# A change to a kernel

A Trainium2 kernel in Tile for eight cores. Each change is traced through the code before it is run; then its result is given, and at the end why.

## The inputs

From the reference program:

~~~python
D_MODEL = 1024
BATCH = 1
SEQ = 1024
DEPTH = 1
N_META = 16
CHUNK = 128
META_PAD = CHUNK - N_META
RET_HEADS = 4
RET_DK = 128
RET_DV = 256
ATT_HEADS = 8
ATT_GROUPS = 2
ATT_HD = 128
WINDOW = 128
ROPE_THETA = 10000.0
EPS = 1e-6
NEG_INF = -1e30
RET_QK = RET_HEADS * RET_DK
RET_V = RET_HEADS * RET_DV
ATT_Q = ATT_HEADS * ATT_HD
ATT_KV = ATT_GROUPS * ATT_HD
IN_SPLIT = (RET_QK, RET_QK, RET_V, RET_V, ATT_Q, ATT_KV, ATT_KV, ATT_Q, D_MODEL, D_MODEL)
D_IN = 2 * RET_QK + 2 * RET_V + 2 * ATT_Q + 2 * ATT_KV + 2 * D_MODEL
kernel_name = "hybrid_retention_swa_encoder_block"
_drawn_inputs = setup_float32
def setup_float32(seed: int = 0) -> dict:
    key = jax.random.key(0)
    ks = jax.random.split(key, 12)
    f32 = jnp.float32
    nrm = jax.random.normal
    base_decay = jnp.log(2.0 ** (5.0 + jnp.arange(RET_HEADS, dtype=f32)) - 1.0)
    return {
        "x": nrm(ks[0], (BATCH, SEQ, D_MODEL), f32),
        "meta_tokens": nrm(ks[1], (N_META, D_MODEL), f32),
        "pre_norm_w": 1.0 + 0.02 * nrm(ks[2], (DEPTH, D_MODEL), f32),
        "w_in": nrm(ks[3], (DEPTH, D_MODEL, D_IN), f32) * D_MODEL ** -0.5,
        "ret_decay_fwd": base_decay[None] + 0.1 * nrm(ks[4], (DEPTH, RET_HEADS), f32),
        "ret_decay_bwd": base_decay[None] + 0.1 * nrm(ks[5], (DEPTH, RET_HEADS), f32),
        "ret_norm_w": 1.0 + 0.02 * nrm(ks[6], (DEPTH, RET_V), f32),
        "w_ret_branch": nrm(ks[7], (DEPTH, RET_V, D_MODEL), f32) * RET_V ** -0.5,
        "attn_sink": 0.5 * nrm(ks[8], (DEPTH, ATT_HEADS), f32),
        "w_attn_branch": nrm(ks[9], (DEPTH, ATT_Q, D_MODEL), f32) * ATT_Q ** -0.5,
        "w_out": nrm(ks[10], (DEPTH, D_MODEL, D_MODEL), f32) * D_MODEL ** -0.5,
        "post_norm_w": 1.0 + 0.02 * nrm(ks[11], (DEPTH, D_MODEL), f32),
    }
def setup_float32(seed=0):
    import zlib
    import numpy as np
    out = dict(_drawn_inputs(seed))
    spreads = {}
    factors = {}
    for name, (base, spread) in spreads.items():
        noise = np.random.default_rng([zlib.crc32(name.encode()), seed]).standard_normal(out[name].shape)
        drawn = base * np.exp(spread * noise) if base else spread * noise
        out[name] = __import__('jax').numpy.asarray(drawn.astype(out[name].dtype))
    for name, factor in factors.items():
        out[name] = (out[name] * factor).astype(out[name].dtype)
    return out
def setup_inputs():
    return {k: jnp.asarray(v).astype(jnp.bfloat16) for k, v in setup_float32(0).items()}
~~~

## The kernel

This version passes the check below. Parts that the changes do not touch are left out, as marked.

~~~python
import math
import ml_dtypes
import numpy as np
import concourse.bass as bass
import concourse.tile as tile
from concourse import mybir
from concourse.libnrt import (
    PhysicalAddress,
    get_dma_mask_from_physical,
    logical_to_physical_core_id,
)
F32 = mybir.dt.float32
# ... lines 13 to 17 left out
P = 128
D = 1024
NK = 8
EPS = 1e-6
# ... lines 22 to 44 stand in the diff
    i = np.arange(P)[:, None]
    prev = np.where(j >= i, 0.0, neg)
    nxt = np.where(j <= i, 0.0, neg)
    out = np.full((2, P, 3, 2 * P), neg, np.float32)
    for t in range(2):
        for v in range(3):
            if not (v == 0 and t == 0):
                out[t, :, v, 0:P] = prev
            if not (v == 2 and t == 1):
# ... lines 54 to 75 stand in the diff
    meta = ins["meta_tokens"]
    w_in = ins["w_in"][0]
    w_rb = ins["w_ret_branch"][0]
    w_ab = ins["w_attn_branch"][0]
    w_o = ins["w_out"][0]
# ... lines 81 to 83 left out
    colc_d = nc.inline_tensor(_col_consts(), name="c_col")
    ident_d = nc.inline_tensor(np.eye(P).astype(ml_dtypes.bfloat16), name="c_ident")
    def wview(w, col, n):
        return w[:, bass.ds(col, n)].rearrange("(k p) n -> p k n", p=P)
    def wslice(w, col, n):
        return w[:, col:col + n].rearrange("(k p) n -> p k n", p=P)
    with (
        tc.sbuf_pool(name="per", bufs=1) as per,
        tc.sbuf_pool(name="big", bufs=1) as big,
        tc.sbuf_pool(name="wk", bufs=2) as wk,
        tc.psum_pool(name="ps", bufs=1) as ps,
        tc.manual_schedule(engines={ENG.PE, ENG.SP, ENG.Activation, ENG.DVE, ENG.Pool}),
    ):
        wg1 = big.tile([P, NK, 512], BF16, name="wg1", offset=0)
        wg2 = big.tile([P, NK, 512], BF16, name="wg2", offset=8192)
        wo = [big.tile([P, NK, 512], BF16, name=f"wo{q}", offset=8192 * q) for q in range(2)]
        wg3 = big.tile([P, NK, 512], BF16, name="wg3", offset=16384)
        yr = big.tile([P, 8, P], F32, name="yr", offset=16384)
        ya = big.tile([P, 8, P], F32, name="ya", offset=16384 + 4096)
        wrb = [big.tile([P, NK, 512], BF16, name=f"wrb{q}", offset=24576 + 8192 * q) for q in range(2)]
        row1 = big.tile([P, 512], F32, name="row1", offset=24576)
        delta = big.tile([P, 896], F32, name="delta", offset=24576 + 2048)
# ... lines 106 to 118 stand in the diff
        bias_m = per.tile([P, 2, 3, 257], BF16, name="bias_m")
        fin = [per.tile([P, D], BF16, name=f"fin{r}") for r in range(7)]
# ... lines 121 to 159 stand in the diff
            nc.gpsimd.memset(fac[:, j:j + 1], v)
        lnscale = per.tile([P, 1], F32, name="lnscale")
        nc.gpsimd.memset(lnscale[:], math.log(SCALE))
        mhalf = per.tile([P, 1], F32, name="mhalf")
        nc.gpsimd.memset(mhalf[:], -0.5)
        for f in fin[6:]:
            nc.gpsimd.memset(f[:], 0.0)
        for f in fin[:6]:
# ... lines 168 to 190 stand in the diff
            nc.scalar.activation(ssc[:, 4:6], colc[:, 4:6], AF.Exp, bias=lnscale[:], scale=lgf)
            nc.gpsimd.tensor_scalar_mul(ssc[:, 4:6], ssc[:, 4:6], colc[:, 6:7])
        def consts_d():
            nc.vector.tensor_scalar_mul(dneg[:], delta[:], nlgb)
            nc.vector.scalar_tensor_tensor(delta[:], delta[:], lgf, dneg[:], ALU.mult, ALU.min)
        def consts_g():
            for a in range(2):
                nc.gpsimd.tensor_copy(bias_m[:, a, :, 0:1], sinkb[:, a:a + 1].unsqueeze(1).to_broadcast([P, 3, 1]))
        def consts_e():
            nc.scalar.activation(dtab[:], delta[:], AF.Exp, bias=lnscale[:])
# ... lines 201 to 208 stand in the diff
            nc.gpsimd.tensor_scalar_add(ap, ap, eps)
            nc.gpsimd.tensor_tensor(ap, ap, mhalf[0:n, :], ALU.pow)
        def prep_sq(i):
            junk = wk.tile([P, D], BF16, name="junk", tag="J", bufs=1)
            n = 16 if i == META else P
            nc.scalar.activation(junk[0:n, :], xt[i][0:n, :], AF.Square, scale=1.0 / 32, accum_out=ssq[0:n, i:i + 1])
            powh(ssq[0:n, i:i + 1], EPS, n)
            nc.gpsimd.tensor_tensor(rs[0:n, i, :], ssq[0:n, i:i + 1].to_broadcast([n, 5]), fac[0:n, :], ALU.mult)
        def prep_t(i):
            n = 16 if i == META else P
            src = xt[i]
            if i == MINE:
                src = xt[0]
                nc.vector.tensor_scalar_mul(src[:], xt[i][:], r_(i, 0))
            tp = ps.tile([P, NK, P], BF16, name="tp", tag="tp", bufs=2)
# ... lines 224 to 236 stand in the diff
            b = wk.tile([P, 256], F32, name="rb", tag="C", bufs=3)
            av = a[0:pn, 0:n * 128]
            cos = rope[0:pn, i, 0:64].unsqueeze(1)
            sn = rope[0:pn, i, 64:128].unsqueeze(1)
            sv = src.rearrange("p (n f) -> p n f", f=64)
            s4 = src.rearrange("p (n two f) -> p n two f", two=2, f=64)
            b4 = b[0:pn, 0:n * 128].rearrange("p (n two f) -> p n two f", two=2, f=64)
            nc.vector.scalar_tensor_tensor(av.rearrange("p (n f) -> p n f", f=64), sv, sc, cos.to_broadcast([pn, 2 * n, 64]), ALU.mult, ALU.mult)
            nc.vector.scalar_tensor_tensor(b4[:, :, 0, :], s4[:, :, 1, :], nsc, sn.to_broadcast([pn, n, 64]), ALU.mult, ALU.mult)
# ... lines 246 to 259 stand in the diff
        kms = per.tile([16, 2, P], BF16, name="kms")
        def arms():
            for arm in tc.SwitchCoreId([ENG.Pool], n=256):
                base = arm.logical - arm.logical % 8
                rank = arm.logical % 8
                def to(r, arm=arm, base=base):
                    phys = logical_to_physical_core_id(base + r, arm.node_id_4, trn_type="TRN2")
                    pa = PhysicalAddress.from_phys(phys, node_id=arm.node_id_4)
                    mask = get_dma_mask_from_physical(arm.pa.phys, phys)
                    return dict(pid=pa.pnc, routing_id=pa.rid, dma_engine_mask=mask)
                yield rank, to
# ... lines 271 to 280 stand in the diff
            def g1v_e(i):
                nc.scalar.activation(vr[i][:], vps[i][:, 0:256], AF.Copy, scale=r_(i, 0))
            def g1k(i):
                pt = proj(i, wg1, 256, 512)
# ... lines 285 to 297 stand in the diff
                    nc.tensor.transpose(tp[:, j, :], krot[c][:, j * P:(j + 1) * P], ident[:])
                nc.scalar.copy(kqT[:, c, :, :], tp[:, 0:2, :])
            def states():
                ep = ps.tile([P, 512], F32, name="ep", tag="pj", bufs=4)
                for c in range(4):
                    nc.tensor.matmul(ep[:, 0:256], ksend[c][:], vr[c][:], start=(c == 0), stop=False)
                nc.tensor.matmul(ep[:, 0:256], kms[:, 0, :], vr[META][0:16, :], start=False, stop=True)
                nc.scalar.copy(e_src[:], ep[:, 0:256])
                for rank, to in arms():
                    cc.remote_dma(e_recv[:], e_src[:], remote_sem=s_e, **to(rank ^ 4))
                cc.wait_inc(s_e, 8, acquire=[e_recv[:]])
                mp = ps.tile([P, 512], F32, name="mp", tag="pj", bufs=4)
                nc.tensor.matmul(mp[:, 0:256], kms[:, 1, :], vr[META][0:16, :], start=True, stop=True)
# ... lines 311 to 339 stand in the diff
                th = wk.tile([P, 512], F32, name="th", tag="A")
                nc.scalar.activation(th[:], pt[:], AF.Tanh, scale=r_(c, 4))
                gth[c] = (th, pt)
            def g3_e(c):
                th, pt = gth[c]
                nc.vector.scalar_tensor_tensor(gact[c][:], th[:], 1.0, pt[:], ALU.add, ALU.mult)
                nc.vector.scalar_tensor_tensor(gact[c][:, 0:256], gact[c][:, 0:256], r_(c, 4), nw[:], ALU.mult, ALU.mult)
# ... lines 347 to 351 left out
            def r_scores(j):
                sp = ps.tile([P, 512], F32, name="sp", tag="sc", bufs=2)
                nc.tensor.matmul(sp[:], kqT[:, j, 0, :], kqT[:, :, 1, :], start=True, stop=True)
                nc.vector.tensor_tensor(am[j][:], sp[:], dtab[:, 384 - 128 * j:896 - 128 * j], ALU.mult)
            def q_scale():
                nc.gpsimd.tensor_tensor(q1T[:], kqT[:, :, 1, :], tab1[:].rearrange("p (c t) -> p c t", c=4), ALU.mult)
                nc.gpsimd.tensor_tensor(q2T[:], kqT[:, :, 1, :], tab2[:].rearrange("p (c t) -> p c t", c=4), ALU.mult)
            obs = {}
            def r_out(c):
                op = ps.tile([P, 512], F32, name="op", tag="pj", bufs=4)
# ... lines 362 to 371 left out
            def r_norm(c):
                op, mv = obs[c]
                on = wk.tile([P, 256], F32, name="on", tag="B", bufs=3)
                nc.vector.tensor_scalar(on[:], op[:, 0:256], mv[:, 0:1], mv[:, 1:2], ALU.subtract, ALU.mult)
                ob = wk.tile([P, 256], BF16, name="ob", tag="ob")
                nc.gpsimd.tensor_tensor(ob[:], on[:], gact[c][:, 0:256], ALU.mult)
                obs[c] = ob
            def o_transpose(src, dst):
                tp = ps.tile([P, NK, P], BF16, name="tpo", tag="tp", bufs=2)
                for j in range(2):
                    nc.tensor.transpose(tp[:, j, :], src[:, j * P:(j + 1) * P], ident[:])
                nc.scalar.copy(dst[:], tp[:, 0:2, :])
            def r_tr(c):
                o_transpose(obs[c], orT[c])
            def r_send():
                for rank, to in arms():
                    for c in range(4):
                        cc.remote_dma(or_recv[:, rank % 4, :, :], orT[c][:], remote_sem=s_or, **to(rank // 4 * 4 + c))
                cc.wait_inc(s_or, 64, acquire=[or_recv[:]])
            dens, pbs, pTs, oas = {}, {}, {}, {}
            def a_scores(c):
                v = 0 if c == 0 else (2 if c == 3 else 1)
                den = wk.tile([P, 2], F32, name="den")
                ngm = wk.tile([P, 2], F32, name="ngm")
                pb = wk.tile([P, 2, 640], BF16, name="pb")
# ... lines 397 to 404 stand in the diff
                dens[c], pbs[c] = den, pb
            def p_transpose(c):
                pb = pbs[c]
                tp = ps.tile([P, NK, P], BF16, name="tpp", tag="tp", bufs=2)
                for a in range(2):
                    for j in range(3):
                        nc.tensor.transpose(tp[:, a * 3 + j, :], pb[:, a, 128 + j * P:128 + (j + 1) * P], ident[:])
                    nc.tensor.transpose(tp[0:16, 6 + a, :], pb[:, a, 512:528], ident[:])
                pT = wk.tile([P, NK, P], BF16, name="pT", tag="A")
                nc.vector.tensor_copy(pT[:, 0:3, :], tp[:, 0:3, :])
                nc.scalar.copy(pT[:, 3:6, :], tp[:, 3:6, :])
                nc.scalar.copy(pT[0:16, 6:8, :], tp[0:16, 6:8, :])
                pTs[c] = pT
            def pv(c):
                pT, den = pTs[c], dens[c]
                rd = wk.tile([P, 2], F32, name="rd")
                nc.vector.reciprocal(rd[:], den[:])
# ... lines 422 to 428 stand in the diff
                    nc.tensor.matmul(op[:, a * P:(a + 1) * P], pT[0:16, 6 + a, :], va[META][0:16, :], start=False, stop=True)
                for a in range(2):
                    nc.vector.scalar_tensor_tensor(oa[:, a * P:(a + 1) * P], op[:, a * P:(a + 1) * P], rd[:, a:a + 1], gact[c][:, 256 + a * P:256 + (a + 1) * P], ALU.mult, ALU.mult)
                oas[c] = oa
            def a_tr(c):
                o_transpose(oas[c], oaT[c])
            def a_send():
                for rank, to in arms():
                    for c in range(4):
                        cc.remote_dma(oa_recv[:, rank % 4, :, :], oaT[c][:], remote_sem=s_oa, **to(rank // 4 * 4 + c))
                cc.wait_inc(s_oa, 64, acquire=[oa_recv[:]])
            tg = per.tile([P, 16, P], BF16, name="tg")
            gps = {}
            def gate(q, lo=0, hi=4):
                if lo == 0:
                    gps[q] = ps.tile([P, 4, P], F32, name="pg", tag="pj", bufs=4)
                pt = gps[q]
                for m in range(lo, hi):
                    for k in range(NK):
                        nc.tensor.matmul(pt[:, m, :], wgate[q][:, k, m * P:(m + 1) * P], xT[MINE][:, k, :], start=(k == 0), stop=(k == NK - 1))
                if hi == 4:
                    nc.scalar.activation(tg[:, q * 4:(q + 1) * 4, :], pt[:], AF.Tanh, scale=0.5)
            mix = xT[1]
            def branch(w, q, recv, dst, goff):
                pt = ps.tile([P, 4, P], F32, name="py", tag="pj", bufs=4)
                for m in range(4):
                    for k in range(NK):
                        nc.tensor.matmul(pt[:, m, :], w[q][:, k, m * P:(m + 1) * P], recv[:, k // 2, k % 2, :], start=(k == 0), stop=(k == NK - 1))
# ... lines 457 to 506 stand in the diff
            a_transpose(1)
            va_e(2)
            r_scores(1)
            g2(3)
# ... lines 511 to 569 stand in the diff
            gate(3, 2, 4)
            for q in range(2):
                branch(wrb, q, or_recv, yr, 0)
# ... lines 573 to 605 stand in the diff
~~~

## The check

Each version is built for the chip and then run in the instruction-level simulator with its race detector on. The run must end, and the outputs must be finite and agree with the reference within bounds. A version can fail by a data race, a semaphore race, a deadlock, NaN or inf, wrong values, a read of memory that it has not written, or a refusal by the build. The simulator fills memory that was never written with NaN and refuses most reads of bytes that still belong to an earlier tile. Tile gives a tile its slot at its first write; tiles of one tag take their slots in the order in which the code first writes them, while other ready work may be reordered; a deadlock over slots is found when the kernel is built.

## Change 1, to the kernel above

~~~diff
--- before.py
+++ after.py
@@ -22,23 +22,28 @@
 SCALE = 128 ** -0.5
 O_RQ, O_RK, O_RV, O_RG = 0, 512, 1024, 2048
 O_AQ, O_AK, O_AV, O_AG, O_GATE = 3072, 4096, 4352, 4608, 5632
-HALO, META, MINE = 4, 5, 6
+META, MINE = 4, 5
 KW = 401
 def input_shard_spec():
-    return {}
+    head = (None, ("core_b", "hbm"))
+    return {
+        "x": (None, ("core_a",), None),
+        "ret_decay_fwd": head,
+        "ret_decay_bwd": head,
+        "ret_norm_w": head,
+        "attn_sink": head,
+    }
 def _rope_table():
     inv = 10000.0 ** (-np.arange(64, dtype=np.float64) * 2.0 / 128)
     ang = np.arange(1040, dtype=np.float64)[:, None] * inv[None, :]
     full = np.concatenate([np.cos(ang), np.sin(ang)], axis=1).astype(np.float32)
-    out = np.zeros((2, P, 6, P), np.float32)
+    out = np.zeros((2, P, 5, P), np.float32)
     for t in range(2):
         for c in range(4):
             s = 16 + t * 512 + c * P
             out[t, :, c] = full[s:s + P]
-        s = 16 + 512 - 128 * t
-        out[t, :, HALO] = full[s:s + P]
         out[t, :16, META] = full[:16]
-    return out.reshape(2 * P, 6 * P)
+    return out.reshape(2 * P, 5 * P)
 def _mask_table():
     neg = -1e30
     j = np.arange(P)[None, :]
@@ -54,22 +59,20 @@
                 out[t, :, v, P:2 * P] = nxt
     return out.reshape(2 * P, 3 * 2 * P).astype(ml_dtypes.bfloat16)
 def _col_consts():
-    out = np.zeros((8, P, 56), np.float32)
+    out = np.zeros((2, P, 18), np.float32)
     p = np.arange(P)
-    for r in range(8):
-        t, h = r // 4, r % 4
-        f, g = 8 + h, 8 + 4 + h
+    for t in range(2):
         for c in range(4):
-            out[r, :, c] = (511 - (128 * c + p)) if t == 0 else (128 * c + p)
-        out[r, :16, 4] = 527 - p[:16]
-        out[r, :16, 5] = 15 - p[:16]
-        out[r, :, 6] = 1 - t
-        out[r, :, f] = 1.0
-        out[r, :, 8 + g] = -1.0
-        out[r, :, 16 + (g if t else f)] = 1.0
-        out[r, :, 24 + (f if t else g)] = 2 * t - 1
-        out[r, :, 32 + g] = 513.0 * (1 - t)
-    return out.reshape(8 * P, 56)
+            out[t, :, c] = (511 - (128 * c + p)) if t == 0 else (128 * c + p)
+        out[t, :16, 4] = 527 - p[:16]
+        out[t, :16, 5] = 15 - p[:16]
+        out[t, :, 6] = 1 - t
+        out[t, :, 8 + 0] = 1.0
+        out[t, :, 8 + 3] = -1.0
+        out[t, :, 8 + 4 + t] = 1.0
+        out[t, :, 8 + 6 + (1 - t)] = 2 * t - 1
+        out[t, :, 8 + 8 + 1] = 513.0 * (1 - t)
+    return out.reshape(2 * P, 18)
 def kernel(tc, ins, outs):
     nc = tc.nc
     x = ins["x"][0]
@@ -106,13 +109,17 @@
         dneg = big.tile([P, 896], F32, name="dneg", offset=24576 + 2048 + 3584)
         wgate = [per.tile([P, NK, 512], BF16, name=f"wgate{q}") for q in range(4)]
         wab = [per.tile([P, NK, 512], BF16, name=f"wab{q}") for q in range(2)]
-        xt = [per.tile([P, D], BF16, name=f"xt{i}") for i in range(7)]
-        xT = [per.tile([P, NK, P], BF16, name=f"xT{i}") for i in range(7)]
-        rope = per.tile([P, 6, P], F32, name="rope")
-        colc = per.tile([P, 56], F32, name="colc")
+        xt = [per.tile([P, D], BF16, name=f"xt{i}") for i in range(6)]
+        xT = [per.tile([P, NK, P], BF16, name=f"xT{i}") for i in range(6)]
+        rope = per.tile([P, 5, P], F32, name="rope")
+        colc = per.tile([P, 18], F32, name="colc")
         ident = per.tile([P, P], BF16, name="ident")
-        prew = per.tile([P, NK], BF16, name="prew")
-        dec8 = per.tile([P, 8], BF16, name="dec8")
+        prew = per.tile([P, NK], F32, name="prew")
+        dec2 = per.tile([P, 2], BF16, name="dec2")
+        prew_r = per.tile([NK, P], BF16, name="prew_r")
+        warm = per.tile([P, 512], BF16, name="warm")
+        ak_halo = per.tile([P, P], BF16, name="ak_halo")
+        va_halo = per.tile([P, P], BF16, name="va_halo")
         sinkb = per.tile([P, 2], BF16, name="sinkb")
         nw = per.tile([P, 256], BF16, name="nw")
         postw = per.tile([P, D], BF16, name="postw")
@@ -121,39 +128,42 @@
         e_recv = per.tile([P, 256], BF16, name="e_recv")
         or_recv = per.tile([P, 4, 2, P], BF16, name="or_recv")
         oa_recv = per.tile([P, 4, 2, P], BF16, name="oa_recv")
-        nc.scalar.dma_start(out=dec8[:, 0:4], in_=ins["ret_decay_fwd"][0:1, :].partition_broadcast(P))
-        nc.scalar.dma_start(out=dec8[:, 4:8], in_=ins["ret_decay_bwd"][0:1, :].partition_broadcast(P))
+        nc.vector.memset(warm[:], 0.0)
         nc.scalar.dma_start(out=ident[:], in_=ident_d[:, :])
+        nc.scalar.dma_start(out=prew_r[:], in_=ins["pre_norm_w"][0].rearrange("(k p) -> k p", p=P))
         nc.scalar.dma_start(out=xt[META][0:16, :], in_=meta[:, :])
-        nc.scalar.dma_start(out=prew[:], in_=ins["pre_norm_w"][0].rearrange("(k p) -> p k", p=P))
+        nc.scalar.dma_start(out=dec2[:, 0:1], in_=ins["ret_decay_fwd"][0:1, :].partition_broadcast(P))
+        nc.scalar.dma_start(out=dec2[:, 1:2], in_=ins["ret_decay_bwd"][0:1, :].partition_broadcast(P))
+        def load_x(c):
+            nc.sync.dma_start(out=xt[c][:], in_=x[c * P:(c + 1) * P, :])
+        def load_w(tiles, w, lo):
+            for q, tile_ in enumerate(tiles):
+                for j in range(4):
+                    nc.sync.dma_start(out=tile_[:, 2 * j:2 * j + 2, :], in_=wslice(w, lo + q * 512, 512)[:, 2 * j:2 * j + 2, :])
+        load_x(0)
+        load_x(1)
         pid = nc.sync.partition_id()
+        h = nc.sync.snap(pid % 4)
         t = nc.sync.snap(pid // 4)
-        h = nc.sync.snap(pid % 4)
         hg = nc.sync.snap(h // 2)
-        def load_x(c):
-            nc.sync.dma_start(out=xt[c][:], in_=x[bass.ds(t * 512 + c * 128, 128), :])
-        load_x(0)
         nc.sync.dma_start(out=wg1[:, :, 0:256], in_=wview(w_in, h * 256 + O_RV, 256))
-        load_x(1)
-        nc.sync.dma_start(out=colc[:], in_=colc_d[bass.ds(pid * P, P), :])
         load_x(2)
         nc.sync.dma_start(out=wg1[:, :, 256:384], in_=wview(w_in, h * 128 + O_RK, 128))
         nc.sync.dma_start(out=wg1[:, :, 384:512], in_=wview(w_in, h * 128 + O_RQ, 128))
+        nc.sync.dma_start(out=colc[:], in_=colc_d[bass.ds(t * P, P), :])
+        load_x(3)
         nc.sync.dma_start(out=rope[:].rearrange("p a b -> p (a b)"), in_=rope_d[bass.ds(t * P, P), :])
-        load_x(3)
-        nc.sync.dma_start(out=wg2[:, :, 256:512], in_=wview(w_in, h * 256 + O_AQ, 256))
         nc.sync.dma_start(out=wg2[:, :, 0:128], in_=wview(w_in, hg * 128 + O_AK, 128))
         nc.sync.dma_start(out=wg2[:, :, 128:256], in_=wview(w_in, hg * 128 + O_AV, 128))
-        nc.sync.dma_start(out=xt[HALO][:], in_=x[bass.ds(t * (-128) + 512, 128), :])
+        nc.sync.dma_start(out=wg2[:, :, 256:512], in_=wview(w_in, h * 256 + O_AQ, 256))
+        nc.sync.dma_start(out=xt[MINE][:], in_=x[bass.ds(h * 128, 128), :])
         nc.sync.dma_start(out=wg3[:, :, 0:256], in_=wview(w_in, h * 256 + O_RG, 256))
         nc.sync.dma_start(out=wg3[:, :, 256:512], in_=wview(w_in, h * 256 + O_AG, 256))
-        nc.sync.dma_start(out=sinkb[:], in_=ins["attn_sink"][0:1, bass.ds(h * 2, 2)].partition_broadcast(P))
-        nc.sync.dma_start(out=nw[:], in_=ins["ret_norm_w"][0:1, bass.ds(h * 256, 256)].partition_broadcast(P))
+        nc.sync.dma_start(out=sinkb[:], in_=ins["attn_sink"][0:1, :].partition_broadcast(P))
+        nc.sync.dma_start(out=nw[:], in_=ins["ret_norm_w"][0:1, :].partition_broadcast(P))
         for a in range(2):
             nc.sync.dma_start(out=bias_m[:, a, :, 1:257], in_=mask_d[bass.ds(t * P, P), :].rearrange("p (v k) -> p v k", v=3))
-        nc.sync.dma_start(out=xt[MINE][:], in_=x[bass.ds(pid * 128, 128), :])
-        for q in range(4):
-            nc.sync.dma_start(out=wgate[q][:], in_=wslice(w_in, O_GATE + q * 512, 512))
+        load_w(wgate, w_in, O_GATE)
         nc.sync.dma_start(out=postw[:], in_=ins["post_norm_w"][0:1, :].partition_broadcast(P))
         fac = per.tile([P, 5], F32, name="fac")
         for j, v in enumerate((1.0, -1.0, SCALE, -SCALE, 0.5)):
@@ -168,23 +178,23 @@
             nc.vector.memset(f[:], 0.0)
         nc.gpsimd.iota(delta[:], pattern=[[1, 896]], base=-384, channel_multiplier=-1, allow_small_or_imprecise_dtypes=True)
         nc.gpsimd.iota(row1[:], pattern=[[1, 512]], base=1, channel_multiplier=0, allow_small_or_imprecise_dtypes=True)
-        tabs = per.tile([P, 8], F32, name="tabs")
-        lg8 = per.tile([P, 8], F32, name="lg8")
-        lgsel = per.tile([P, 6, 8], F32, name="lgsel")
-        sm = per.tile([P, 6], F32, name="sm")
+        tabs = per.tile([P, 2], F32, name="tabs")
+        lg2d = per.tile([P, 2], F32, name="lg2d")
+        lgsel = per.tile([P, 5, 2], F32, name="lgsel")
+        sm = per.tile([P, 5], F32, name="sm")
         lgf, nlgb, lgs, lg2s, lg2b = (sm[:, j:j + 1] for j in range(5))
         ssc = per.tile([P, 6], F32, name="ssc")
         dtab = per.tile([P, 896], F32, name="dtab")
         tab1 = per.tile([P, 512], BF16, name="tab1")
         tab2 = per.tile([P, 512], BF16, name="tab2")
         def consts_a():
-            nc.scalar.activation(tabs[:], dec8[:], AF.Abs)
+            nc.scalar.activation(tabs[:], dec2[:], AF.Abs)
             nc.scalar.activation(tabs[:], tabs[:], AF.Exp, scale=-1.0)
         def consts_ln():
             nc.scalar.activation(tabs[:], tabs[:], AF.Ln, bias=1.0)
         def consts_b():
-            nc.vector.scalar_tensor_tensor(lg8[:], dec8[:], 0.0, tabs[:], ALU.min, ALU.subtract)
-            nc.vector.tensor_tensor(lgsel[:], lg8[:].unsqueeze(1).to_broadcast([P, 6, 8]), colc[:, 8:56].rearrange("p (a b) -> p a b", a=6), ALU.mult)
+            nc.vector.scalar_tensor_tensor(lg2d[:], dec2[:], 0.0, tabs[:], ALU.min, ALU.subtract)
+            nc.vector.tensor_tensor(lgsel[:], lg2d[:].unsqueeze(1).to_broadcast([P, 5, 2]), colc[:, 8:18].rearrange("p (a b) -> p a b", a=5), ALU.mult)
             nc.vector.tensor_reduce(sm[:], lgsel[:], AX.X, ALU.add)
         def consts_c():
             nc.scalar.activation(ssc[:, 0:4], colc[:, 0:4], AF.Exp, bias=lnscale[:], scale=lgs)
@@ -201,8 +211,8 @@
         def consts_f():
             nc.scalar.activation(tab1[:], row1[:], AF.Exp, scale=lgf)
             nc.scalar.activation(tab2[:], row1[:], AF.Exp, scale=lg2s, bias=lg2b)
-        rs = per.tile([P, 7, 5], F32, name="rs")
-        ssq = per.tile([P, 7], F32, name="ssq")
+        rs = per.tile([P, 6, 5], F32, name="rs")
+        ssq = per.tile([P, 6], F32, name="ssq")
         def r_(i, j):
             return rs[:, i, j:j + 1]
         def powh(ap, eps, n=P):
@@ -224,13 +234,15 @@
             for k in range(NK):
                 nc.tensor.transpose(tp[:, k, 0:n], src[0:n, k * P:(k + 1) * P], ident[0:n, 0:n])
             nc.vector.tensor_tensor(xT[i][:, :, 0:n], tp[:, :, 0:n], prew[:].unsqueeze(2).to_broadcast([P, NK, n]), ALU.mult)
-        def proj(i, w, lo, hi, pt=None):
-            n = 16 if i == META else P
-            if pt is None:
-                pt = ps.tile([P, 512], F32, name="pj", tag="pj", bufs=4)
+        def proj(i, w, lo, hi):
+            pt = ps.tile([P, 512], F32, name="pj", tag="pj", bufs=4)
             for k in range(NK):
-                nc.tensor.matmul(pt[0:n, 0:hi - lo], xT[i][:, k, 0:n], w[:, k, lo:hi], start=(k == 0), stop=(k == NK - 1))
+                nc.tensor.matmul(pt[:, 0:hi - lo], xT[i][:, k, :], w[:, k, lo:hi], start=(k == 0), stop=(k == NK - 1))
             return pt
+        def warmup(n):
+            pt = ps.tile([P, 512], F32, name="pw", tag="pj", bufs=4)
+            for _ in range(n):
+                nc.tensor.matmul(pt[:], warm[:, 0:P], warm[:], start=True, stop=True)
         def rope_ops(dst, src, n, i, sc, nsc):
             pn = 16 if i == META else P
             a = wk.tile([P, 256], F32, name="ra", tag="B", bufs=3)
@@ -246,14 +258,16 @@
             nc.vector.scalar_tensor_tensor(b4[:, :, 1, :], s4[:, :, 0, :], sc, sn.to_broadcast([pn, n, 64]), ALU.mult, ALU.mult)
             nc.gpsimd.tensor_tensor(dst, av, b[0:pn, 0:n * 128], ALU.add)
         kqT = per.tile([P, 4, 2, P], BF16, name="kqT")
-        krot = [per.tile([P, 256], BF16, name=f"krot{i}") if i != HALO else None for i in range(6)]
+        krot = [per.tile([P, 256], BF16, name=f"krot{i}") for i in range(4)]
+        kmrot = per.tile([16, 256], BF16, name="kmrot")
+        mz = per.tile([P, 5, 16], BF16, name="mz")
         ksend = [per.tile([P, P], BF16, name=f"ksend{i}") for i in range(4)]
-        vr = [per.tile([P, 256], BF16, name=f"vr{i}") if i != HALO else None for i in range(6)]
-        arot = [per.tile([P, 384 if i < 4 else 128], BF16, name=f"arot{i}") for i in range(6)]
-        akT = per.tile([P, 6, P], BF16, name="akT")
+        vr = [per.tile([P, 256], BF16, name=f"vr{i}") for i in range(5)]
+        arot = [per.tile([P, 384], BF16, name=f"arot{i}") for i in range(4)]
+        akT = per.tile([P, 4, P], BF16, name="akT")
         akmT = per.tile([P, 16], BF16, name="akmT")
         aqT = per.tile([P, 4, 2, P], BF16, name="aqT")
-        va = [per.tile([P, P], BF16, name=f"va{i}") for i in range(6)]
+        va = [per.tile([P, P], BF16, name=f"va{i}") for i in range(5)]
         gact = [per.tile([P, 512], BF16, name=f"gact{i}") for i in range(4)]
         e_src = per.tile([P, 256], BF16, name="e_src")
         s_meta = per.tile([P, 256], BF16, name="s_meta")
@@ -271,10 +285,10 @@
         NENG = lambda a, b: 16 if a // 4 == b // 4 else 8
         with tc.collective(
             replica_groups=[list(range(8))],
-            shared_outs=[e_recv[:], or_recv[:], oa_recv[:]] + [f[:] for f in fin],
-            sems=10,
+            shared_outs=[e_recv[:], or_recv[:], oa_recv[:], ak_halo[:], va_halo[:]] + [f[:] for f in fin],
+            sems=18,
         ) as cc:
-            s_e, s_or, s_oa, *s_fin = cc.sems
+            s_e, s_or, s_oa, s_h, *s_fin = cc.sems
             vps, kps = {}, {}
             def g1v(i):
                 vps[i] = proj(i, wg1, 0, 256)
@@ -285,13 +299,28 @@
                 rope_ops(krot[i][:], pt[:, 0:256], 2, i, r_(i, 0), r_(i, 1))
             def g1k_e(i):
                 nc.vector.tensor_scalar_mul(ksend[i][:], krot[i][:, 0:128], ssc[:, i:i + 1])
-            def g1meta():
-                pt = proj(META, wg1, 0, 384)
-                nc.scalar.activation(vr[META][0:16, :], pt[0:16, 0:256], AF.Copy, scale=rs[0:16, META, 0:1])
-                rope_ops(krot[META][0:16, 0:128], pt[0:16, 256:384], 1, META, rs[0:16, META, 0:1], rs[0:16, META, 1:2])
-            def g1meta_e():
+            mts = {}
+            def meta_mm():
+                pt = ps.tile([P, 512], F32, name="mt", tag="pj", bufs=4)
+                for j, (w, lo) in enumerate(((wg1, 0), (wg1, 128), (wg1, 256), (wg2, 0), (wg2, 128))):
+                    for k in range(NK):
+                        nc.tensor.matmul(pt[:, j * 16:(j + 1) * 16], w[:, k, lo:lo + P], xT[META][:, k, 0:16], start=(k == 0), stop=(k == NK - 1))
+                nc.scalar.copy(mz[:].rearrange("p a b -> p (a b)"), pt[:, 0:80])
+            def meta_tr():
+                tp = ps.tile([P, NK, P], BF16, name="tpm", tag="tp", bufs=2)
+                for j in range(5):
+                    nc.tensor.transpose(tp[0:16, j, :], mz[:, j, :], ident[:])
+                rm = rs[0:16, META, 0:1]
+                rope_ops(kmrot[:], tp[0:16, 2:4, :].rearrange("p a b -> p (a b)"), 2, META, rm, rs[0:16, META, 1:2])
+                nc.scalar.activation(vr[META][0:16, :], tp[0:16, 0:2, :].rearrange("p a b -> p (a b)"), AF.Copy, scale=rm)
+                nc.scalar.activation(va[META][0:16, :], tp[0:16, 4, :], AF.Copy, scale=rm)
+            def meta_e():
                 for j in range(2):
-                    nc.gpsimd.tensor_scalar_mul(kms[:, j, :], krot[META][0:16, 0:128], ssc[0:16, 4 + j:5 + j])
+                    nc.vector.tensor_scalar_mul(kms[:, j, :], kmrot[:, 0:P], ssc[0:16, 4 + j:5 + j])
+            def meta_ktr():
+                tp = ps.tile([P, NK, P], BF16, name="tpn", tag="tp", bufs=2)
+                nc.tensor.transpose(tp[:, 0, 0:16], kmrot[:, P:2 * P], ident[0:16, 0:16])
+                nc.scalar.copy(akmT[:], tp[:, 0, 0:16])
             def kq_transpose(c):
                 tp = ps.tile([P, NK, P], BF16, name="tpk", tag="tp", bufs=2)
                 for j in range(2):
@@ -311,29 +340,24 @@
                 nc.scalar.copy(s_meta[:], mp[:, 0:256])
             vas = {}
             def g2(i):
-                own = i < 4
-                n = 16 if i == META else P
-                pt = proj(i, wg2, 0, 512 if own else 256)
-                rope_ops(arot[i][0:n, 0:128], pt[0:n, 0:128], 1, i, rs[0:n, i, 0:1], rs[0:n, i, 1:2])
-                if own:
-                    rope_ops(arot[i][:, 128:384], pt[:, 256:512], 2, i, r_(i, 2), r_(i, 3))
+                pt = proj(i, wg2, 0, 512)
+                rope_ops(arot[i][:, 0:128], pt[:, 0:128], 1, i, r_(i, 0), r_(i, 1))
+                rope_ops(arot[i][:, 128:384], pt[:, 256:512], 2, i, r_(i, 2), r_(i, 3))
                 vas[i] = pt
             def va_e(i):
-                n = 16 if i == META else P
-                nc.scalar.activation(va[i][0:n, :], vas[i][0:n, 128:256], AF.Copy, scale=rs[0:n, i, 0:1])
+                nc.scalar.activation(va[i][:], vas[i][:, 128:256], AF.Copy, scale=r_(i, 0))
             def a_transpose(i):
-                n = 16 if i == META else P
                 tp = ps.tile([P, NK, P], BF16, name="tpa", tag="tp", bufs=2)
-                for j in range(3 if i < 4 else 1):
-                    nc.tensor.transpose(tp[:, j, 0:n], arot[i][0:n, j * P:(j + 1) * P], ident[0:n, 0:n])
-                if i < 4:
-                    nc.scalar.copy(akT[:, i + 1, :], tp[:, 0, :])
-                    nc.scalar.copy(aqT[:, i, :, :], tp[:, 1:3, :])
-                elif i == HALO:
-                    nc.scalar.copy(akT[:, 0, :], tp[:, 0, :])
-                    nc.vector.tensor_copy(akT[:, 5, :], tp[:, 0, :])
-                else:
-                    nc.scalar.copy(akmT[:], tp[:, 0, 0:16])
+                for j in range(3):
+                    nc.tensor.transpose(tp[:, j, :], arot[i][:, j * P:(j + 1) * P], ident[:])
+                nc.scalar.copy(akT[:, i, :], tp[:, 0, :])
+                nc.scalar.copy(aqT[:, i, :, :], tp[:, 1:3, :])
+            def halo_send():
+                for rank, to in arms():
+                    e = 3 if rank < 4 else 0
+                    cc.remote_dma(ak_halo[:], akT[:, e, :], remote_sem=s_h, **to(rank ^ 4))
+                    cc.remote_dma(va_halo[:], va[e][:], remote_sem=s_h, **to(rank ^ 4))
+                cc.wait_inc(s_h, 16, acquire=[ak_halo[:], va_halo[:]])
             gth = {}
             def g3(c):
                 pt = proj(c, wg3, 0, 512)
@@ -397,8 +421,14 @@
                 for a in range(2):
                     sp = ps.tile([P, 512], F32, name="spa", tag="sc", bufs=2)
                     nc.tensor.matmul(sp[:, 0:257], ident[:], bias_m[:, a, v, :], start=True, stop=False, skip_group_check=True)
-                    nc.tensor.matmul(sp[:, 1:257].rearrange("p (j k) -> p j k", j=2), aqT[:, c, a, :], akT[:, c:c + 3:2, :], start=False, stop=False, skip_group_check=True)
-                    nc.tensor.matmul(sp[:, 257:385], aqT[:, c, a, :], akT[:, c + 1, :], start=True, stop=False, skip_group_check=True)
+                    if c in (0, 3):
+                        pk = ak_halo[:] if c == 0 else akT[:, c - 1, :]
+                        nk = ak_halo[:] if c == 3 else akT[:, c + 1, :]
+                        nc.tensor.matmul(sp[:, 1:129], aqT[:, c, a, :], pk, start=False, stop=False, skip_group_check=True)
+                        nc.tensor.matmul(sp[:, 129:257], aqT[:, c, a, :], nk, start=False, stop=False, skip_group_check=True)
+                    else:
+                        nc.tensor.matmul(sp[:, 1:257].rearrange("p (j k) -> p j k", j=2), aqT[:, c, a, :], akT[:, c - 1:c + 2:2, :], start=False, stop=False, skip_group_check=True)
+                    nc.tensor.matmul(sp[:, 257:385], aqT[:, c, a, :], akT[:, c, :], start=True, stop=False, skip_group_check=True)
                     nc.tensor.matmul(sp[:, 385:401], aqT[:, c, a, :], akmT[:], start=True, stop=True, skip_group_check=True)
                     nc.vector.tensor_reduce(ngm[:, a:a + 1], sp[:, 0:KW], AX.X, ALU.max, negate=True)
                     nc.scalar.activation(pb[:, a, 127:127 + KW], sp[:, 0:KW], AF.Exp, bias=ngm[:, a:a + 1], accum_out=den[:, a:a + 1])
@@ -422,7 +452,7 @@
                 nc.vector.tensor_scalar_mul(rd[:], rd[:], r_(c, 4))
                 oa = wk.tile([P, 256], BF16, name="oa")
                 op = ps.tile([P, 512], F32, name="opa", tag="pj", bufs=4)
-                vs = [va[HALO] if c == 0 else va[c - 1], va[HALO] if c == 3 else va[c + 1], va[c]]
+                vs = [va_halo if c == 0 else va[c - 1], va_halo if c == 3 else va[c + 1], va[c]]
                 for a in range(2):
                     for j in range(3):
                         nc.tensor.matmul(op[:, a * P:(a + 1) * P], pT[:, a * 3 + j, :], vs[j][:], start=(j == 0), stop=False)
@@ -457,50 +487,56 @@
                 nc.vector.scalar_tensor_tensor(dst[:, q * 4:(q + 1) * 4, :], tg[:, goff + q * 4:goff + (q + 1) * 4, :], 1.0, pt[:], ALU.add, ALU.mult)
             def mixq(q):
                 nc.vector.tensor_add(mix[:, q * 4:(q + 1) * 4, :], ya[:, q * 4:(q + 1) * 4, :], yr[:, q * 4:(q + 1) * 4, :])
+            warmup(8)
             consts_a()
+            tpw = ps.tile([P, NK, P], BF16, name="tpw", tag="tp", bufs=2)
+            nc.tensor.transpose(tpw[:, 0, 0:NK], prew_r[:], ident[0:NK, 0:NK])
+            nc.vector.tensor_copy(prew[:], tpw[:, 0, 0:NK])
             for i in (META, 0, 1):
                 prep_sq(i)
                 prep_t(i)
+            warmup(4)
             consts_ln()
             g1v(0)
-            g1v(1)
             prep_sq(2)
             prep_t(2)
+            g1v(1)
             consts_b()
             g1v_e(0)
             g1v_e(1)
             g1v(2)
             consts_c()
+            prep_sq(3)
+            prep_t(3)
             g1k(0)
             g1v_e(2)
             g1k(1)
-            prep_sq(3)
-            prep_t(3)
             g1k_e(0)
-            g1meta()
             g1k(2)
             g1k_e(1)
-            g1meta_e()
             g1v(3)
             g1k(3)
             g1v_e(3)
             g1k_e(2)
-            prep_sq(HALO)
+            prep_sq(MINE)
+            meta_mm()
             consts_d()
             g1k_e(3)
-            prep_t(HALO)
             g2(0)
-            states()
+            meta_tr()
             kq_transpose(0)
             kq_transpose(1)
             va_e(0)
+            meta_e()
             g2(1)
+            states()
             kq_transpose(2)
             kq_transpose(3)
             consts_e()
-            consts_f()
             a_transpose(0)
             va_e(1)
+            meta_ktr()
+            consts_f()
             r_scores(0)
             g2(2)
             q_scale()
@@ -511,59 +547,53 @@
             a_transpose(2)
             va_e(3)
             r_scores(2)
-            g2(HALO)
-            g2(META)
+            prep_t(MINE)
+            load_w(wrb, w_rb, 0)
+            load_w(wab, w_ab, 0)
+            load_w(wo, w_o, 0)
+            g3(0)
             a_transpose(3)
-            va_e(HALO)
-            va_e(META)
+            halo_send()
+            consts_g()
             r_scores(3)
-            for src, dst in ((w_rb, wrb), (w_ab, wab), (w_o, wo)):
-                for q in range(2):
-                    nc.sync.dma_start(out=dst[q][:], in_=wslice(src, q * 512, 512))
-            consts_g()
-            g3(0)
-            a_transpose(HALO)
-            a_transpose(META)
+            g3_e(0)
+            g3(1)
             r_out(0)
-            g3_e(0)
-            prep_sq(MINE)
-            g3(1)
+            a_scores(1)
+            g3_e(1)
             r_norm(0)
             r_out(1)
-            a_scores(0)
-            g3_e(1)
-            prep_t(MINE)
             g3(2)
             r_norm(1)
+            p_transpose(1)
+            r_tr(0)
+            a_scores(2)
             r_out(2)
-            r_tr(0)
-            p_transpose(0)
-            a_scores(1)
             g3_e(2)
+            r_norm(2)
+            r_tr(1)
             g3(3)
-            r_norm(2)
             r_out(3)
-            r_tr(1)
-            pv(0)
-            p_transpose(1)
-            a_scores(2)
+            pv(1)
+            p_transpose(2)
+            r_norm(3)
+            a_scores(0)
             g3_e(3)
-            r_norm(3)
             gate(0)
             r_tr(2)
-            pv(1)
-            a_tr(0)
-            p_transpose(2)
+            a_tr(1)
+            pv(2)
+            p_transpose(0)
             a_scores(3)
             gate(1)
             r_tr(3)
             r_send()
-            pv(2)
-            a_tr(1)
+            a_tr(2)
+            pv(0)
             p_transpose(3)
             gate(2)
+            a_tr(0)
             pv(3)
-            a_tr(2)
             gate(3, 0, 2)
             a_tr(3)
             a_send()
@@ -573,33 +603,37 @@
             for q in range(2):
                 branch(wab, q, oa_recv, ya, 8)
                 mixq(q)
-            po = [ps.tile([P, 512], F32, name=f"po{n}", tag="pj", bufs=4) for n in range(2)]
+            cols = ((0, 512), (512, 768), (768, 1024))
+            po = [ps.tile([P, 512], F32, name=f"po{n}", tag="pj", bufs=4) for n in range(3)]
             for half in range(2):
-                for n in range(2):
+                for n, (lo, hi) in enumerate(cols):
                     for k in range(half * 4, half * 4 + 4):
-                        nc.tensor.matmul(po[n][:], mix[:, k, :], wo[n][:, k, :], start=(k == 0), stop=(k == NK - 1))
-            fs = per.tile([P, 4], F32, name="fs")
+                        nc.tensor.matmul(po[n][:, 0:hi - lo], mix[:, k, :], wo[lo // 512][:, k, lo % 512:lo % 512 + hi - lo], start=(k == 0), stop=(k == NK - 1))
+            fs = per.tile([P, 6], F32, name="fs")
             fo = xT[2][:].rearrange("p k n -> p (k n)")
             sqj = xT[0][:].rearrange("p k n -> p (k n)")
-            tmps = []
-            for n in range(2):
-                sl = slice(n * 512, (n + 1) * 512)
-                nc.scalar.activation(sqj[:, sl], po[n][:], AF.Square, scale=1.0 / 32, accum_out=fs[:, n:n + 1])
-                if n == 0:
-                    nc.gpsimd.tensor_scalar_add(fs[:, 2:3], fs[:, 0:1], 4.0 * EPS)
-                tmp = wk.tile([P, 512], F32, name="tmpo", tag="A")
-                nc.vector.tensor_tensor(tmp[:], po[n][:], postw[:, sl], ALU.mult)
-                tmps.append(tmp)
-            nc.gpsimd.tensor_tensor(fs[:, 3:4], fs[:, 1:2], fs[:, 2:3], ALU.add)
-            nc.gpsimd.tensor_tensor(fs[:, 3:4], fs[:, 3:4], mhalf[:], ALU.pow)
-            for n in range(2):
-                sl = slice(n * 512, (n + 1) * 512)
-                nc.vector.scalar_tensor_tensor(fo[:, sl], tmps[n][:], fs[:, 3:4], xt[MINE][:, sl], ALU.mult, ALU.add)
+            tmpo = wk.tile([P, D], F32, name="tmpo", bufs=1)
+            nc.scalar.activation(fs[:, 5:6], mhalf[:], AF.Square)
+            nc.scalar.activation(fs[:, 5:6], fs[:, 5:6], AF.Sqrt)
+            for n, (lo, hi) in enumerate(cols):
+                nc.scalar.activation(sqj[:, lo:hi], po[n][:, 0:hi - lo], AF.Square, scale=1.0 / 32, accum_out=fs[:, n:n + 1])
+                nc.vector.tensor_tensor(tmpo[:, lo:hi], po[n][:, 0:hi - lo], postw[:, lo:hi], ALU.mult)
+                if n == 1:
+                    nc.vector.tensor_scalar(fs[:, 3:4], fs[:, 0:1], fs[:, 1:2], 4.0 * EPS, ALU.add, ALU.add)
+            nc.scalar.activation(fs[:, 4:5], fs[:, 2:3], AF.Sqrt, bias=fs[:, 3:4])
+            nc.vector.reciprocal(fs[:, 4:5], fs[:, 4:5])
+            for lo, hi in cols:
+                nc.vector.scalar_tensor_tensor(fo[:, lo:hi], tmpo[:, lo:hi], fs[:, 4:5], xt[MINE][:, lo:hi], ALU.mult, ALU.add)
             for rank, to in arms():
-                if rank:
-                    cc.remote_dma(fin[rank - 1][:], fo, remote_sem=s_fin[rank - 1], **to(0))
-                else:
+                for j in range(2):
+                    sl = slice(j * 512, (j + 1) * 512)
                     for r in range(1, 8):
-                        cc.wait_inc(s_fin[r - 1], NENG(0, r), acquire=[fin[r - 1][:]])
-        for r in range(8):
-            nc.sync.dma_start(out=out[r * P:(r + 1) * P, :], in_=fin[r - 1][:] if r else fo)
+                        if rank == r:
+                            cc.remote_dma(fin[r - 1][:, sl], fo[:, sl], remote_sem=s_fin[2 * r - 2 + j], **to(0))
+                        elif rank == 0:
+                            cc.wait_inc(s_fin[2 * r - 2 + j], NENG(0, r), acquire=[fin[r - 1][:, sl]])
+        for j in range(2):
+            sl = slice(j * 512, (j + 1) * 512)
+            for r in (0, 4, 1, 5, 2, 6, 3, 7):
+                eng = nc.sync if r < 4 else nc.scalar
+                eng.dma_start(out=out[r * P:(r + 1) * P, sl], in_=fin[r - 1][:, sl] if r else fo[:, sl])
~~~

### Trace

1. Hunks, in order.
- Constants: HALO goes, META=4, MINE=5; a shard spec for five inputs; rope table 5 blocks; column table [2,P,18].
- Tiles: `xt`, `xT` six each; `prew` F32; new `dec2`, `prew_r`, `warm`, `ak_halo`, `va_halo`.
- Loads: local `x` slices, `load_w` in quarters, whole-slice `sinkb` and `nw`.
- Decay constants: two columns, five selector rows.
- `proj` without META; `warmup` on tag `pj`.
- New `kmrot`, `mz`; `akT` four blocks; `va`, `vr` five.
- Semaphores 10 to 18, with `s_h`.
- META path: `meta_mm`, `meta_tr`, `meta_e`, `meta_ktr`.
- `halo_send`; edge branches in `a_scores` and `pv`.
- Reordered body; three `po` tiles; Sqrt-based norm; halved final sends; output on two queues.

2. Do the sharded shapes match their readers? `x` split in two gives 512 rows; `load_x(c)` reads c=0: 0:128, c=1: 128:256, c=3: 384:512. `xt[MINE]` reads `h * 128`, so for pid 6 (t=1, h=2) local row 256 is global 768 = 6*128. Decays become one column, sink 2, norm weight 256, matching `dec2[:, 0:1]`, `sinkb` [P,2] and `nw` [P,256]. This needs core_a to be pid//4 and (core_b, hbm) to be pid%4. The axis definition is not printed, so this point stays a residual risk.

3. Does the column table still select correctly? Row a, column b sits at 8+2a+b. `8 + 0` is row 0 fwd = 1, `8 + 3` is row 1 bwd = -1. `8 + 4 + t` is row 2: fwd for t=0, bwd for t=1. `8 + 6 + (1 - t)` is row 3 with 2t-1. `8 + 8 + 1` is row 4 bwd with 513(1-t). The old table had the same meaning per head, with an unused sixth row. `colc[:, 8:18]` has 10 elements for a=5, b=2.

4. Space in bytes per partition, each tile rounded to 32. Saved: `xt` and `xT` 4096, rope 512, colc 128, lgsel 128, rs 32, arot 512, akT 512, va 256, in all 6176. `krot` loses META's 512 and `kmrot` adds 512; `vr` keeps five. Added: warm 1024, prew_r 256, halos 512, mz 160, `tmpo` 4096, in all 6048. The need falls by 128 from a version that fits. PSUM: tp 2 + pj 4 + sc 2 = 8 banks, as before.

5. Who writes `prew` before `prep_t(META)`? `tpw` comes from `prew_r[:]` [8,128] with `ident[0:NK, 0:NK]`, bf16 to bf16, giving [128,8]; VectorE copies it to F32. The transposed pre-norm weight has the old layout: column k, partition p. `warm` is memset before `warmup(8)`, and its PSUM result has no reader, so its slot frees after the last matmul.

6. META. `mt` gets five groups of 16 columns in one bank, j=0 at 0:16, j=4 at 64:80. Each `start` clears the bank's bits, but the Trainium skill's PSUM page says bits are cleared and data kept, and each earlier group is already complete. `mz` receives all 80 columns. The transposes give [16,128] blocks: 0:2 value, 2 retention key, 3 attention key, 4 attention value. `kmrot` is [ret key | att key]; `kms` takes 0:P, `meta_ktr` takes P:2P into `akmT`. rope with n=2, pn=16 reads `rope[0:16, 4]`, which `out[t, :16, META]` fills. The scale `rm` is applied once, at rope and at the copies. `meta_e` stands before `states()`, which reads `kms` and `vr[META]`. Each VectorE op here has at most one PSUM tensor.

7. Halo exchange. Rank 1 sends block 3 to rank 5; rank 5 sends block 0 to rank 1. Its readers want exactly global block 4 at c=3 of t=0 and block 3 at c=0 of t=1. Both DMAs raise `s_h`; a cross-half transfer counts 8 as in `cc.wait_inc(s_e, 8...)`, so 16 is both. Can 16 be reached early? The two transfers contribute exactly 16 together, so only full arrival meets it. `akT[:, 3, :]` and `va[3]` are written by `a_transpose(3)` and `va_e(3)` before the call. Each core sends before it waits, and nothing a send needs comes after the peer's wait. The halo tiles have their own names in `per`, so no earlier tile holds the bytes.

8. Edge scores. c=1 reads `akT[:, 0:3:2]`, c=2 `akT[:, 1:4:2]`; c=0 uses halo and block 1; c=3 uses block 2 and halo. Two matmuls over 1:129 and 129:257 accumulate on the mask written by the 0:257 start matmul. The next start at 257 leaves those finished sums alone. For t=0, c=0 the prev mask is -1e30, so the unsuitable halo drops out finitely; likewise the next block at t=1, c=3. `vs` uses the same order prev, next, own. `consts_g` fills bias column 0 before `a_scores(1)`.

9. Slots under the new order 1,2,0,3. Tag A: th0, th1, th2, pT1; th3 follows `g3_e(2)`; pT2 follows `pv(1)`; pT0 needs th3 or pT2 gone, and `g3_e(3)` precedes; pT3 follows `pv(2)` and `pv(0)`. `den`: `pv(1)` precedes `a_scores(0)`, `pv(2)` precedes `a_scores(3)`. `pb`: `p_transpose(1)` precedes `a_scores(0)`. `oa`: `a_tr(1)` before `pv(2)`, `a_tr(2)` before `pv(0)`, `a_tr(0)` before `pv(3)`. `ob`: `r_tr(0)` precedes `r_norm(2)`, `r_tr(1)` precedes `r_norm(3)`. No cycle. pj: the early run is pw, pw, g1v(0), g1v(1), and g1v(2) reuses a pw slot; later a g3 tile and one `op` are live together at most, beside short-lived ones.

10. Overlaid weights. `load_w(wo...)` overwrites wg1 and wg2: the last readers, `meta_mm` and `g2(3)`, precede it. `wrb` overwrites row1, delta and dneg: `consts_e` and `consts_f` precede. `yr` over wg3 follows `g3(3)`. `prep_t(MINE)` scales into `xt[0]`, read last by `prep_t(0)`.

11. Tail. `po` covers 512, 256, 256 columns; n=2 reads `wo[1]` 256:512. `fs[:, 3]` = fs0+fs1+4eps, then Sqrt(fs2 + fs3) and the VectorE reciprocal equal the old pow(-0.5). The dummy Square reads the initialised `mhalf`; 0.25 is legal for Sqrt. The Trainium skill's ScalarE page measures Sqrt error as small, far below bf16. Three `po` tiles fit four slots beside the last `py`.

12. Final sends. Index `2 * r - 2 + j` runs 0 to 13, and 4+14 = 18 semaphores. Each half has its own semaphore and an acquire on its own slice. Other ranks read the memset `fin`. Output slices are disjoint over the two queues, and the reads depend on `fo` and on the acquired `fin`.

13. Weighing. No fault was followed to a failure. The riskiest new access is the peer's write of `ak_halo` and `va_halo`, closed by `cc.wait_inc(s_h, 16, acquire=[ak_halo[:], va_halo[:]])`. What is left is the unprinted shard axes and the omitted lines. The forecast is a pass.

Verdict before the run: it passes the check (chance of passing: 83 in 100).

### Result

The version read memory that it had not written, or went out of bounds.

~~~text
concourse.bass_interp.WorkerFailure: Worker process crashed during simulation: 1 (exit code 1), 2 (exit code 1), 5 (exit code 1), 6 (exit code 1)
Worker 1 raised RuntimeError: Attempt to read data for sbuf tensor gact3_265 (id: 103) accessed memory that's uninitialized
(The other workers' errors are in this exception's `raised`, and on stderr.)
~~~

## Trying a fix

Worker 1 reports a read of `gact3_265` in SBUF before it was written; the line names workers 1, 2, 5 and 6 as crashed. The only printed writer of `gact[3]` is `g3_e(3)`. `r_norm(3)` reads `gact[3][:, 0:256]` in its `nc.gpsimd.tensor_tensor(ob[:], on[:], gact[c][:, 0:256], ALU.mult)`. The reordered body calls `r_norm(3)`, then `a_scores(0)`, then `g3_e(3)`, so the read comes first in program order and has no earlier write to wait for. The old body had `g3_e(3)` directly before `r_norm(3)`. A repair has to put the write first. Moving `r_norm(3)` behind `g3_e(3)` restores that pair and leaves the attention order alone. Chunks 0, 1 and 2 already have `g3_e` before `r_norm`, and every `pv(c)` follows its `g3_e(c)`.

~~~diff
--- before.py
+++ after.py
@@ -577,7 +577,7 @@
             pv(1)
             p_transpose(2)
-            r_norm(3)
             a_scores(0)
             g3_e(3)
+            r_norm(3)
             gate(0)
             r_tr(2)
~~~

The multiply in `r_norm(3)` now finds both halves of `gact[3]` written. Its `op` lives longer, but up to `gate(0)` only the `g3(3)` tile, this `op` and the tile of `pv(1)` share the four `pj` slots. `ob` is free after `r_tr(1)`, and `r_tr(3)` still follows. The first reads of the halo, the Sqrt tail and the halved sends may not have run yet, so a hidden second fault is the main risk. Chance of passing: 86 in 100.

The patched version passed the check.

The pass confirms that writing `gact[3]` before `r_norm(3)` reads it removes the fault; the patched version was not run on a chip. The patch cures the fault and keeps the attention order of the change. It gives up only the early place of `r_norm(3)`, before `a_scores(0)`. Moving `g3_e(3)` above `r_norm(3)` is another place to mend, not run here. No hunk was tested alone.

## Why change 1 failed

A read depends only on writes that the code places before it; a later write waits for the read instead. Before the change, `g3_e(3)` stood directly above `r_norm(3)`. A chip would be harmed too: by the code's order the product takes whatever bytes SBUF holds and goes through `r_tr(3)` and `r_send()` into the result of the fourth core of each half. The values on a chip were not run.

The trace in hindsight. Step 9 left out the deciding question. It listed `r_norm(3)` and `g3_e(3)` but only as slot holders: "`r_tr(1)` precedes `r_norm(3)`" and, for pT0, "`g3_e(3)` precedes". It never asked who writes `gact[3]` before its first read; "No cycle" answered only the deadlock question. Step 13's forecast of a pass rested on that and was wrong.

A write-before-read pass over `r_norm(0)` to `r_norm(3)` would have shown 3 as the odd one out. The patched version changed nothing but the place of that call and passed.

To carry over. When a change reorders calls that share tiles, check for every tile, those of the last chunk included, that the call writing it still precedes each call reading it; checking slots and deadlock does not cover this.
